# A change to a kernel

A Trainium2 kernel in Tile. Each change is traced through the code before it is run; then its result is given, and at the end why.

## The inputs

From the reference program:

~~~python
D_MODEL = 1024
BATCH = 1
SEQ = 512
DEPTH = 2
N_A_LAYERS = DEPTH // 2
N_B_LAYERS = DEPTH - N_A_LAYERS
CONV_WIDTH = 31
FOX_HEADS = 16
FOX_HEAD_DIM = D_MODEL // FOX_HEADS
MEM_LEN = 256
MEM_HEADS = 4
MEM_HEAD_DIM = D_MODEL // MEM_HEADS
D_FF = 4 * D_MODEL
Q_BLOCK = 128
RMS_EPS = 1e-6
LN_EPS = 1e-5
N_MIXERS = 2
N_HEADS = 16
HEAD_DIM = D_MODEL // N_HEADS
CONV_WIDTH_2 = 3
BRANCHES = ((128, 1), (512, 4), (2048, 16))
NUM_BUCKETS = 32
MAX_DISTANCE = 2048
D_FF_2 = ((8 * D_MODEL // 3 + 255) // 256) * 256
EPS = 1e-6
NEG_INF = -1e30
_drawn_inputs = setup_inputs
def setup_inputs(seed=0):
    out = dict(first_inputs(seed))
    for name, value in second_inputs(seed + 1).items():
        if name != "x":
            out[name + "_2"] = value
    return out
def setup_inputs(seed=0):
    import zlib
    import numpy as np
    out = dict(_drawn_inputs(seed))
    spreads = {}
    factors = {'norm_mem_g': 8.0,
     'norm_memsrc_g': 6.78,
     'conv_pw1_b': 4.607,
     'conv_ln_b': 5.295,
     'kv_norm_g': 3.771,
     'rel_bias_2': 3.053}
    for name, (base, spread) in spreads.items():
        noise = np.random.default_rng([zlib.crc32(name.encode()), seed]).standard_normal(out[name].shape)
        drawn = base * np.exp(spread * noise) if base else spread * noise
        out[name] = __import__('jax').numpy.asarray(drawn.astype(out[name].dtype))
    for name, factor in factors.items():
        out[name] = (out[name] * factor).astype(out[name].dtype)
    return out
~~~

## The kernel

This version passes the check below. Parts that the changes do not touch are left out, as marked.

~~~python
from contextlib import ExitStack
import math
import numpy as np
import concourse.bass as bass
import concourse.tile as tile
from concourse import mybir
F32 = mybir.dt.float32
F32R = mybir.dt.float32r
BF16 = mybir.dt.bfloat16
AF = mybir.ActivationFunctionType
OP = mybir.AluOpType
AX = mybir.AxisListType
P = 128
T = 512
D = 1024
KT = D // P
NT = T // P
FF1 = 4096
FF2 = 2816
TAPS = 31
BIG = 1.0e30
POOL_TAPS = 11
START_AHEAD = 2
JOBS_BEFORE, JOBS_SUMS, JOBS_SPREAD = 9, 12, 13
NORM_AT = (10, 14)
PLAN = ((8, 8), (8, 4), (8, 8), (16, 8), (16, 8), (16, 8), (8, 6), (16, 0))
PLAN_AHEAD = ((8, 8), (8, 8), (8, 8), (8, 8), (16, 8), (16, 8), (8, 6), (16, 0))
AHEAD = 8
BIAS_AHEAD = 3
FRACS = (0.4, 0.35, 0.25)
FIRST_FRACS = (0.55, 0.4, 0.05)
LAST_FRACS = (0.35, 0.4, 0.25)
GAIN_SRC = [
# ... lines 34 to 66 left out
def model_kernel(tc, a, c_mats, c_onehot, c_lnn, out):
    nc = tc.nc
    es = ExitStack()
    def pool(name, bufs=1, stack=None, **kw):
        return (stack or es).enter_context(tc.tile_pool(name=name, bufs=bufs, reuse_waits="tile", **kw))
    def matmul(*args, **kw):
        tc.keep_in_program_order(nc.tensor.matmul(*args, **kw))
    def transpose(*args):
        tc.keep_in_program_order(nc.tensor.transpose(*args))
    def pinned(ins):
        return tc.keep_in_program_order(ins)
    def drain(gen):
        for _ in gen:
            pass
    const = pool("const")
    wraw = pool("wraw")
# ... lines 83 to 85 left out
    def banks(g, s, t):
        if psum:
            psum["stack"].close()
        psum["stack"] = ExitStack()
        psum["pool"] = pool("ps", stack=psum["stack"], space=bass.MemoryType.PSUM)
        psum["bufs"] = {"g": g, "s": s, "t": t}
    def bank(tag="g"):
        return psum["pool"].tile([P, 512], F32, name="ps_" + tag, tag=tag, bufs=psum["bufs"][tag])
    banks(4, 2, 2)
    hp_all = pool("h", 16)
    mats = const.tile([P, 2 * P], F32, name="mats")
# ... lines 97 to 99 left out
    ones = const.tile([P, P], F32, name="ones")
    nc.vector.memset(ones, 1.0)
    mhalf = const.tile([P, 4], F32, name="mhalf")
    nc.vector.memset(mhalf, -0.5)
    x = [const.tile([P, T], F32, name=f"x{k}", tag=f"x{k}") for k in range(KT)]
    rows_total = sum(n for _, n in GAIN_SRC) * KT
    gcols = const.tile([P, rows_total], F32, name="gcols")
    gidx = {}
    def gain(name, i=0):
        c0 = gidx[name] + i * KT
        return gcols[:, c0 : c0 + KT]
    def load_weights(specs, nk=KT):
        raw = wraw.tile([P, KT, 256], F32, name="raw", tag="raw", bufs=3)
# ... lines 113 to 125 left out
    def split_weights(view, shape):
        slot = "ab"[turn[0] // 2 % 2]
        turn[0] += 1
        hi = wsp.tile(shape, F32R, name="whi", tag="whi" + slot, bufs=2)
        lo = wsp.tile(shape, F32R, name="wlo", tag="wlo" + slot, bufs=2)
        nc.scalar.copy(hi, view)
        nc.vector.tensor_tensor(lo, view, hi.bitcast(F32), op=OP.subtract)
        return hi, lo
    def mm3(acc, w, act, start, stop):
        matmul(acc, w[0], act[0], start=start, stop=False)
        matmul(acc, w[0], act[1], start=False, stop=False)
        matmul(acc, w[1], act[0], start=False, stop=stop)
    def prepare(specs, nk):
        raw = load_weights(specs, nk)
        return [split_weights(raw[:, 0:nk, i * P : (i + 1) * P], [P, nk, P]) for i in range(len(specs))]
    def gemm_steps(specs, acts, evac, first=False):
        nk = len(acts)
        for c in range(0, len(specs), 2):
# ... lines 144 to 153 left out
    def run(gen, n):
        for _ in range(n):
            if next(gen, StopIteration) is StopIteration:
                return
    def gemm(*args, hooks=(), **kw):
        gen = gemm_steps(*args, **kw)
        at = 0
        for step, fn in hooks:
            run(gen, step - at)
            at = step
            fn()
        drain(gen)
    def cols(src, r0=0, c0=0, n=KT):
        return [(src, r0, c0 + m * P) for m in range(n)]
    def split_into(hi, lo, src):
        nc.scalar.copy(hi, src)
        nc.vector.tensor_tensor(lo, src, hi.bitcast(F32), op=OP.subtract)
    def split_act(ap, src, tag="a"):
        hi = ap.tile([P, T], F32R, name="ahi", tag=tag)
        lo = ap.tile([P, T], F32R, name="alo", tag=tag)
        split_into(hi, lo, src)
        return hi, lo
    def gained_act(ap, src, g, tag="a"):
        hi = ap.tile([P, T], F32R, name="ahi", tag=tag)
        lo = ap.tile([P, T], F32R, name="alo", tag=tag)
        nc.scalar.activation(hi, src, AF.Identity, scale=g)
        nc.vector.scalar_tensor_tensor(lo, src, g, hi.bitcast(F32), op0=OP.mult, op1=OP.subtract)
        return hi, lo
    class Stats:
        def __init__(self, pl=const):
            self.ssq = pl.tile([P, T], F32, name="ssq", tag="ssq")
            self.pl = pl
            self.n = 0
            self.ssq2 = None
        def add(self, src, split=False):
            if self.n == 0 or (split and self.n == 1):
                dst = self.ssq if self.n == 0 else self.pl.tile([P, T], F32, name="ssq2", tag="ssq2")
                if self.n == 1:
                    self.ssq2 = dst
            else:
                dst = const.tile([P, T], F32, name="sq", tag="sq", bufs=2)
            nc.scalar.activation(dst, src, AF.Square)
            if split and self.n >= 2 and self.n % 2:
                nc.vector.tensor_tensor(self.ssq2, self.ssq2, dst, op=OP.add)
            elif self.n and dst is not self.ssq2:
                nc.gpsimd.tensor_tensor(self.ssq, self.ssq, dst, op=OP.add)
            self.n += 1
        def column_sums(self):
            b = bank("t")
            parts = [self.ssq] if self.ssq2 is None else [self.ssq, self.ssq2]
            for t in range(NT):
                for i, q in enumerate(parts):
                    matmul(
                        b[:, t : t + 1], q[:, t * P : (t + 1) * P], ones[:, 0:1], start=i == 0, stop=i == len(parts) - 1
                    )
            return b[:, 0:NT]
    def rsqrt_mean(sums, eps):
        n = sums.shape[1]
        ms = const.tile([P, n], F32, name="ms", tag=f"ms{n}", bufs=2)
        nc.vector.tensor_scalar(ms, sums, 1.0 / D, eps, op0=OP.mult, op1=OP.add)
        r = const.tile([P, n], F32, name="rtm", tag=f"rtm{n}", bufs=3)
        nc.gpsimd.tensor_tensor(r, ms, mhalf[:, 0:n], op=OP.pow)
        return r
    def across(r):
        b = bank("t")
        for t in range(NT):
            matmul(
                b[:, t * P : (t + 1) * P], r[:, t : t + 1].to_broadcast([P, P]), ident, start=True, stop=True
            )
        rb = const.tile([P, T], F32, name="rb", tag="rb", bufs=2)
        nc.scalar.copy(rb, b)
        return rb
    class Norm:
        def __init__(self, stats, eps=1e-6):
            self.stats, self.eps = stats, eps
        def sums(self):
            self.tm = rsqrt_mean(self.stats.column_sums(), self.eps)
        def spread(self):
            self.b = across(self.tm)
        def hooks(self, s0=NORM_AT[0], s1=NORM_AT[1]):
            return [(s0, self.sums), (s1, self.spread)]
# ... lines 235 to 238 left out
    grow = sp.tile([P, 5, P], F32, name="grow")
# ... lines 240 to 255 left out
    xtok = [sp.tile([P, D], F32, name="xt", tag="tok", bufs=6) for _ in range(NT)]
# ... lines 257 to 259 left out
    def gain_columns(b):
        c0 = 0 if b == 0 else 2 * KT + (b - 1) * P
        m = 2 * KT if b == 0 else min(P, rows_total - c0)
        tp = bank("t")
        transpose(tp[:, 0:m], grow[0:m, b, :], ident[0:m, 0:m])
        nc.scalar.copy(gcols[:, c0 : c0 + m], tp[:, 0:m])
    gain_columns(0)
    ssq_tok = const.tile([P, NT], F32, name="ssq_tok")
    for t in range(NT):
        junk = sp.tile([P, D], BF16, name="junk", tag="junk", bufs=1)
# ... lines 270 to 273 left out
    def normalised_column(k):
        b = bank("s")
        for t in range(NT):
            transpose(b[:, t * P : (t + 1) * P], xtok[t][:, k * P : (k + 1) * P], ident)
        h[k] = gained_act(hp_all, b, gain("norm_mix_g", 0)[:, k : k + 1])
    for l in loads[6:]:
        tc.keep_in_program_order(nc.gpsimd.dma_start(*l))
    xt2 = []
    def residual_load():
        for t in range(NT):
            xt = sp.tile([P, D], F32, name="xt", tag="tok", bufs=6)
            nc.sync.dma_start(xt, a["x"][0, t * P : (t + 1) * P, :])
            xt2.append(xt)
    def residual_column(k):
        b = bank("t")
        for t in range(NT):
            transpose(b[:, t * P : (t + 1) * P], xt2[t][:, k * P : (k + 1) * P], ident)
        nc.scalar.copy(x[k], b)
    pw1 = a["conv_pw1_w"][0]
    dw = gidx["conv_dw_w"]
    def other_gains():
        for b in range(1, 4):
            gain_columns(b)
    us, cv = [], []
    def early_gains():
        for l in loads[1:6]:
            nc.sync.dma_start(*l)
    def pointwise_pair(c, hooks=()):
        res = {}
        def evac(m, acc):
            if m == 0:
                t = cp.tile([P, T], F32, name="sg", tag="tmp", bufs=3)
                nc.scalar.activation(t, acc, AF.Sigmoid, bias=gain("conv_pw1_b", 1)[:, c : c + 1])
                res[0] = t
            else:
                nc.vector.scalar_tensor_tensor(
                    u[:, TAPS - 1 :], acc, gain("conv_pw1_b", 0)[:, c : c + 1], res[0], op0=OP.add, op1=OP.mult
                )
        u = cp.tile([P, TAPS - 1 + T], F32, name="u", tag="u", bufs=KT)
        nc.gpsimd.memset(u[:, 0 : TAPS - 1], 0.0)
        gemm([(pw1, 0, D + c * P), (pw1, 0, c * P)], h, evac, first=c == 0, hooks=hooks)
        us.append(u)
    def depthwise(c):
        u = us[c]
        def tapw(j):
            return gcols[:, dw + j * KT + c : dw + j * KT + c + 1]
# ... lines 320 to 323 left out
        pa = cp.tile([P, T], F32, name="pa", tag="pa", bufs=2)
        for j in range(TAPS - POOL_TAPS, TAPS):
            if j == TAPS - POOL_TAPS:
                nc.scalar.activation(pa, u[:, j : j + T], AF.Identity, scale=tapw(j))
            else:
                pr = cp.tile([P, T], F32, name="pr", tag="pr", bufs=2)
                nc.scalar.activation(pr, u[:, j : j + T], AF.Identity, scale=tapw(j))
                nc.gpsimd.tensor_tensor(pa, pa, pr, op=OP.add)
        v = u[:, TAPS - 1 :]
        nc.vector.tensor_tensor(v, acc, pa, op=OP.add)
        cv.append(v)
    mss = const.tile([P, 4], F32, name="mss")
    memT = []
    mtok = []
    def memory_load():
        nc.vector.memset(mss, 1.0)
        for t in range(2):
            mt = sp.tile([P, D], F32, name="mt", tag="tok", bufs=6)
            nc.sync.dma_start(mt, a["mem"][0, t * P : (t + 1) * P, :])
            junk = sp.tile([P, D], BF16, name="junk", tag="junk", bufs=1)
            pinned(nc.scalar.activation(junk, mt, AF.Square, accum_out=mss[:, t : t + 1]))
            mtok.append(mt)
        rmem = rsqrt_mean(mss, 1e-6)
        for t in range(2):
            nc.gpsimd.tensor_scalar(mtok[t], mtok[t], rmem[:, t : t + 1], 1.0, op0=OP.mult, op1=OP.mult)
    def memory_columns(k):
        b = bank("t")
        for j in range(2):
            for t in range(2):
                transpose(
                    b[:, j * 256 + t * P : j * 256 + (t + 1) * P], mtok[t][:, (k + j) * P : (k + j + 1) * P], ident
                )
        mT = cp.tile([P, 2, 256], F32, name="memT", tag="memT", bufs=4)
        nc.scalar.copy(mT, b)
        memT.append(mT)
    def memory_acts(l):
        res = []
        for k in range(KT):
            g = gain("norm_memsrc_g", l)[:, k : k + 1]
            if k % 2 == 0:
                hi = vp.tile([P, 2, 256], F32R, name="mhi", tag="mhl", bufs=8)
                lo = vp.tile([P, 2, 256], F32R, name="mlo", tag="mhl", bufs=8)
            src = memT[k // 2][:, k % 2, :]
            nc.scalar.activation(hi[:, k % 2, :], src, AF.Identity, scale=g)
            nc.vector.scalar_tensor_tensor(
                lo[:, k % 2, :], src, g, hi[:, k % 2, :].bitcast(F32), op0=OP.mult, op1=OP.subtract
            )
            res.append((hi[:, k % 2, :], lo[:, k % 2, :]))
        return res
    kv_dram = {}
    def memory_gained(l):
        res = []
        for k in range(KT):
            if k % 2 == 0:
                t = vp.tile([P, 2, 256], F32, name="mg", tag="mg", bufs=4)
            nc.scalar.activation(
                t[:, k % 2, :], memT[k // 2][:, k % 2, :], AF.Identity, scale=gain("norm_memsrc_g", l)[:, k : k + 1]
            )
            res.append(t[:, k % 2, :])
        return res
    def memory_kv(l, head, which, acts):
        src = a["mem_wk" if which == "k" else "mem_wv"][l]
        raw = load_weights([(src, 0, head * 256), (src, 0, head * 256 + P)])
# ... lines 387 to 407 left out
        st = cp.tile([P, T], F32, name="kvst", tag="kvst", bufs=2)
        nc.scalar.copy(st, b)
        dt = dram.tile([P, T], F32, name=f"kv{l}{head}{which}", tag=f"kv{l}{head}{which}")
        nc.scalar.dma_start(dt, st)
        kv_dram[l, head, which] = dt
    jobs = [(l, hd, wh) for l in range(2) for wh in "kv" for hd in range(4)]
    def memory_jobs(lo, hi):
        for i in range(lo, hi):
            l, hd, wh = jobs[i]
            memory_kv(l, hd, wh, macts[l])
    def first_columns():
        early_gains()
        for k in range(START_AHEAD):
            normalised_column(k)
# ... lines 422 to 446 left out
    for k in range(KT):
        nc.vector.scalar_tensor_tensor(cv[k], mean, -1.0 / D, cv[k], op0=OP.mult, op1=OP.add)
        st.add(cv[k], split=True)
    lnorm = Norm(st, 1e-5)
    memory_jobs(JOBS_BEFORE, JOBS_SUMS)
# ... lines 452 to 456 left out
    for k in range(KT):
        (nc.vector if k % 2 == 0 else nc.gpsimd).tensor_tensor(cv[k], cv[k], lnorm.b, op=OP.mult)
        nc.scalar.activation(
            cv[k], cv[k], AF.Silu, scale=gain("conv_ln_g")[:, k : k + 1], bias=gain("conv_ln_b")[:, k : k + 1]
# ... lines 461 to 463 left out
    def evac_pw2(m, acc):
        nc.vector.scalar_tensor_tensor(x[m], acc, gain("conv_pw2_b")[:, m : m + 1], x[m], op0=OP.add, op1=OP.add)
        st.add(x[m])
    gemm(cols(a["conv_pw2_w"][0]), h2, evac_pw2, first=True)
    start.close()
    def residual(st):
        def evac(m, acc):
            nc.vector.tensor_tensor(x[m], acc, x[m], op=OP.add)
            if st is not None:
                st.add(x[m])
        return evac
    def memory_attention(l, st):
        nrm = Norm(st)
        banks(3, 3, 2)
        with ExitStack() as s:
            ap = pool("mact", 20, s)
            mp = pool("matt", stack=s)
            h = [gained_act(hp_all, x[k], gain("norm_mem_g", l)[:, k : k + 1]) for k in range(KT)]
            wq, wo = a["mem_wq"][l], a["mem_wo"][l]
            o, qs = [], {}
            def head_q(hd):
                qs[hd] = []
                def evac(m, acc):
                    t = mp.tile([P, T], F32, name="t", tag="tmp", bufs=3)
                    nc.vector.scalar_tensor_tensor(t, acc, 1.0 / 16.0, nrm.b, op0=OP.mult, op1=OP.mult)
                    qs[hd].append(split_act(ap, t))
                return gemm_steps(cols(wq, 0, hd * 256, 2), h, evac, first=hd == 0)
            def load_kv(hd):
                kv = {}
                for wh in "kv":
                    raw = mp.tile([P, 2, 256], F32, name="kvraw", tag="kvraw", bufs=2)
                    nc.sync.dma_start(raw.rearrange("p a b -> p (a b)"), kv_dram[l, hd, wh])
                    hi = mp.tile([P, 2, 256], F32R, name="kvhi", tag="kv", bufs=8)
                    lo = mp.tile([P, 2, 256], F32R, name="kvlo", tag="kv", bufs=8)
                    split_into(hi, lo, raw)
                    kv[wh] = (hi, lo)
                return kv
            gen = head_q(0)
            run(gen, NORM_AT[0])
            nrm.sums()
            run(gen, NORM_AT[1] - NORM_AT[0])
            nrm.spread()
            drain(gen)
            for hd in range(4):
                kv = load_kv(hd)
                fill = head_q(hd + 1) if hd < 3 else gemm_steps(cols(wo), o[0:4], residual(None))
                q = qs[hd]
                es_ = []
                if hd == 0:
                    run(fill, 5)
                for half in range(2):
                    sc = bank("s")
                    for i in range(2):
                        t = half * 2 + i
                        for k in range(2):
                            act = tuple(z[:, t * P : (t + 1) * P] for z in q[k])
                            kk = tuple(z[:, k, :] for z in kv["k"])
                            mm3(sc[:, i * 256 : (i + 1) * 256], act, kk, k == 0, k == 1)
                    nm = mp.tile([P, 2], F32, name="nm", tag="nm", bufs=4)
                    nc.vector.tensor_reduce(
                        nm, sc.rearrange("p (a b) -> p a b", a=2), axis=AX.X, op=OP.max, negate=True
                    )
                    e = mp.tile([P, T], F32, name="e", tag="e", bufs=3)
                    sm = mp.tile([P, 2], F32, name="sm", tag="sm", bufs=4)
                    for i in range(2):
                        nc.scalar.activation(
                            e[:, i * 256 : (i + 1) * 256], sc[:, i * 256 : (i + 1) * 256], AF.Exp,
                            bias=nm[:, i : i + 1], accum_out=sm[:, i : i + 1],
                        )
                    rs = mp.tile([P, 2], F32, name="rs", tag="rs", bufs=4)
                    nc.vector.reciprocal(rs, sm)
                    for i in range(2):
                        ev = e[:, i * 256 : (i + 1) * 256]
                        nc.gpsimd.tensor_scalar(ev, ev, rs[:, i : i + 1], 1.0, op0=OP.mult, op1=OP.mult)
                    es_.append(e)
                run(fill, 8 if hd else 6)
                pts = []
                for j in range(2):
                    pt = bank("t")
                    for t in range(NT):
                        c0 = (t % 2) * 256 + j * P
                        transpose(pt[:, t * P : (t + 1) * P], es_[t // 2][:, c0 : c0 + P], ident)
                    hi = mp.tile([P, T], F32R, name="phi", tag="p", bufs=4)
                    lo = mp.tile([P, T], F32R, name="plo", tag="p", bufs=4)
                    split_into(hi, lo, pt)
                    pts.append((hi, lo))
                run(fill, 8 if hd else 5)
                for m in range(2):
                    po = bank("s")
                    for j in range(2):
                        w = tuple(z[:, j, m * P : (m + 1) * P] for z in kv["v"])
                        mm3(po, w, pts[j], j == 0, j == 1)
                    o.append(split_act(ap, po))
                drain(fill)
            st2 = Stats()
            gemm(cols(wo, 4 * P), o[4:8], residual(st2), first=True)
        return st2
    def ff_sqrelu(l, st, last=None):
        nrm = Norm(st)
        with ExitStack() as s:
            ap = pool("fact", 22, s)
            fp = pool("fftmp", stack=s)
            h = [gained_act(hp_all, x[k], gain("norm_ff_g", l)[:, k : k + 1]) for k in range(KT)]
            st2 = Stats()
            for hc in range(FF1 // D):
                hid = []
                def evac(m, acc, hid=hid):
                    t = fp.tile([P, T], F32, name="t", tag="t", bufs=4)
                    nc.vector.scalar_tensor_tensor(t, acc, 0.0, nrm.b, op0=OP.max, op1=OP.mult)
                    u = fp.tile([P, T], F32, name="u", tag="u", bufs=4)
                    nc.scalar.activation(u, t, AF.Square)
                    hid.append(split_act(ap, u))
                gemm(cols(a["ff_w1"][l], 0, hc * D), h, evac, first=hc == 0, hooks=nrm.hooks() if hc == 0 else ())
                final = hc == FF1 // D - 1
                gemm(
                    cols(a["ff_w2"][l], hc * D, 0), hid, (last or residual(st2)) if final else residual(None), first=True
                )
        return st2
    def swiglu(l, st, last=None, finish=None):
        nrm = Norm(st)
        banks(4, 2, 2)
        with ExitStack() as s:
            ap = pool("gact", 22, s)
            fp = pool("gtmp", stack=s)
            h = [gained_act(hp_all, x[k], gain("ffn_norm_2", l)[:, k : k + 1]) for k in range(KT)]
            st2 = Stats()
            wg, wu, wd = a["ffn_w_gate_2"][l], a["ffn_w_up_2"][l], a["ffn_w_down_2"][l]
            m0 = 0
            for n in (8, 8, 6):
                hid = []
                for j in range(n):
                    c = (m0 + j) * P
                    res = {}
                    def evac(m, acc, res=res, hid=hid):
                        if m == 0:
                            t = fp.tile([P, T], F32, name="t", tag="t", bufs=4)
                            nc.vector.tensor_tensor(t, acc, nrm.b, op=OP.mult)
                            g = fp.tile([P, T], F32, name="g", tag="g", bufs=4)
                            nc.scalar.activation(g, t, AF.Silu)
                            nc.gpsimd.tensor_tensor(g, g, nrm.b, op=OP.mult)
                            res[0] = g
                        else:
                            u = fp.tile([P, T], F32, name="u", tag="u", bufs=4)
                            nc.vector.tensor_tensor(u, acc, res[0], op=OP.mult)
                            hid.append(split_act(ap, u))
                    first = m0 + j == 0
                    gemm([(wg, 0, c), (wu, 0, c)], h, evac, first=first, hooks=nrm.hooks() if first else ())
                final = m0 + n == FF2 // P
                n_cols = 6 if final and finish else KT
                gemm(cols(wd, m0 * P, 0, n_cols), hid, (last or residual(st2)) if final else residual(None), first=True)
                if n_cols < KT:
                    finish(cols(wd, m0 * P, n_cols * P, KT - n_cols), hid)
                m0 += n
        return st2
    def heads_attention(specs, fold, h, nrm, bias_of, hp, wo, prologue, ahead=0):
        banks(2, 3, 3)
        o, qk, vg = [], {}, {}
        halves = [slice(0, 64), slice(64, 128)]
        pieces = []
        def tick():
            if pieces:
                pieces.pop(0)[1]()
        def flush(owner):
            while any(key == owner for key, fn in pieces):
                tick()
        def parts_of(owner, view, nk, width, f, cuts, pl, tag):
            w = []
            def gained(v, k0, n):
                ins = nc.gpsimd.tensor_tensor(
                    v, v, f[:, k0 : k0 + n].unsqueeze(2).to_broadcast([P, n, width]), op=OP.mult
                )
                if owner[1] > 0:
                    pinned(ins)
            def high(v, k0, n):
                if not w:
                    w.append(pl.tile([P, nk, width], F32R, name="whi", tag="whi" + tag, bufs=2))
                    w.append(pl.tile([P, nk, width], F32R, name="wlo", tag="wlo" + tag, bufs=2))
                nc.scalar.copy(w[0][:, k0 : k0 + n, :], v)
            def low(v, k0, n):
                nc.vector.tensor_tensor(
                    w[1][:, k0 : k0 + n, :], v, w[0][:, k0 : k0 + n, :].bitcast(F32), op=OP.subtract
                )
            n = nk // cuts
            for k0 in range(0, nk, n):
                v = view[:, k0 : k0 + n, :]
                for fn in (gained, high, low) if f is not None else (high, low):
                    pieces.append((owner, lambda fn=fn, v=v, k0=k0: fn(v, k0, n)))
            return w
        class KeysQueries:
            def __init__(self, pair):
                self.pair, self.at, self.w = pair, 0, {}
                self.raw = load_weights(
                    [(specs[z][0], 0, specs[z][1] + pair * P) for z in "kq"]
                )
                qk[pair] = {}
                self.weights(0)
            def weights(self, m):
                f = None if fold is None else fold["kq"[m]]
                self.w[m] = parts_of(
                    ("kq", self.pair, m), self.raw[:, :, m * P : (m + 1) * P], KT, P, f, 2, wsp, "a"
                )
            def evac(self, m, acc):
                t = hp.tile([P, T], F32, name="t", tag="tmp", bufs=3)
                nc.vector.scalar_tensor_tensor(t, acc, 1.0 if m == 0 else -0.125, nrm.b, op0=OP.mult, op1=OP.mult)
                hi = hp.tile([P, 2, T], F32R, name="qk", tag=("kh", "q")[m], bufs=(1, 2)[m])
                lo = hi if m else hp.tile([P, T], F32R, name="kl", tag="kl", bufs=1)
                for e in range(2):
                    own, other = halves[e], halves[1 - e]
                    nc.scalar.copy(hi[own, e, :], t[own, :])
                    dst = hi[other, e, :] if m else lo[own, :]
                    nc.vector.tensor_tensor(dst, t[own, :], hi[own, e, :].bitcast(F32), op=OP.subtract)
                if m == 0:
                    for e in range(2):
                        nc.vector.tensor_copy(hi[halves[1 - e], e, :], hi[halves[e], e, :].bitcast(F32))
                qk[self.pair][m] = (hi, lo)
            def products(self):
                if self.pair == 0:
                    self.weights(1)
                    order = [(m, k) for k in range(KT) for m in range(2)]
                else:
                    order = [(m, k) for m in range(2) for k in range(KT)]
                acc = {}
                for m, k in order:
                    if m not in acc:
                        flush(("kq", self.pair, m))
                        acc[m] = bank("g")
                    mm3(acc[m], (self.w[m][0][:, k, :], self.w[m][1][:, k, :]), h[k], k == 0, k == KT - 1)
                    if k == KT - 1:
                        self.evac(m, acc[m])
                    yield
        kqs = {}
        def kq_run(pair, n):
            for _ in range(n):
                kq = kqs[pair][0]
                run(kqs[pair][1], 1)
                kq.at += 1
                if kq.at == (16 if pair == 0 else 8) and pair < 7:
                    nxt = KeysQueries(pair + 1)
                    kqs[pair + 1] = (nxt, nxt.products())
                if kq.at == 16 and pair < 7:
                    kqs[pair + 1][0].weights(1)
                tick()
        def v_steps(grp):
            vg[grp] = []
            c0 = specs["v"][1] + grp * 256
            raw = load_weights([(specs["v"][0], 0, c0), (specs["v"][0], 0, c0 + P)])
            w = []
            for j in range(2):
                f = None if fold is None else fold["v"][:, 4 * j : 4 * j + 4]
                w.append(parts_of(("v", grp), raw[:, 4 * j : 4 * j + 4, :], 4, 256, f, 2, wsp, "b"))
            def products():
                flush(("v", grp))
                for tt in range(2):
                    b = bank("g")
                    for t2 in range(2):
                        t = tt * 2 + t2
                        for k in range(KT):
                            wv = tuple(z[:, k % 4, :] for z in w[k // 4])
                            act = tuple(z[:, t * P : (t + 1) * P] for z in h[k])
                            mm3(b[:, t2 * 256 : (t2 + 1) * 256], act, wv, k == 0, k == KT - 1)
                            if t2 == 1 and k == KT - 1:
                                evac(tt, b)
                            if k % 2 == 1:
                                yield
            def evac(tt, b):
                vt = hp.tile([P, 2, 256], F32, name="vt", tag="tmp", bufs=3)
                for i in range(2):
                    nc.scalar.activation(
                        vt[:, i, :], b[:, i * 256 : (i + 1) * 256], AF.Identity,
                        scale=nrm.tm[:, tt * 2 + i : tt * 2 + i + 1],
                    )
                    v = hp.tile([P, 4, P], F32R, name="v", tag="v", bufs=8)
                    src = vt[:, i, :].rearrange("p (h f) -> p h f", h=4)
                    nc.scalar.copy(v[:, :, 0:64], src)
                    nc.vector.tensor_tensor(v[:, :, 64:128], src, v[:, :, 0:64].bitcast(F32), op=OP.subtract)
                    vg[grp].append(v)
            return products()
        class Output:
            def __init__(self, grp):
                self.grp, self.w = grp, {}
                self.raw = wraw.tile([P, 2, D], F32, name="raw", tag="raw", bufs=3)
                nc.sync.dma_start(
                    self.raw, wo[2 * grp * P : 2 * (grp + 1) * P, :].rearrange("(k p) n -> p k n", p=P)
                )
            def weights(self, j):
                if j not in self.w:
                    self.w[j] = parts_of(
                        ("w", self.grp, j), self.raw[:, :, j * 512 : (j + 1) * 512], 2, 512, None, 2, wsp,
                        "a" if self.grp == 3 else "b",
                    )
            def product(self, acc, m, k):
                j, c = m // 4, m % 4 * P
                flush(("w", self.grp, j))
                mm3(acc, tuple(z[:, k, c : c + P] for z in self.w[j]), o[2 * self.grp + k], k == 0, k == 1)
            def steps(self):
                for m in range(KT):
                    acc = bank("g")
                    for k in range(2):
                        self.product(acc, m, k)
                        if k == 1:
                            nc.vector.tensor_tensor(x[m], acc, x[m], op=OP.add)
                        yield
            def last(self, st):
                evac = residual(st)
                for c in range(0, KT, 4):
                    acc = [bank("ggss"[i]) for i in range(4)]
                    for k in range(2):
                        for i in range(4):
                            self.product(acc[i], c + i, k)
                            if k == 1:
                                evac(c + i, acc[i])
        biases, bias_fns = {}, {}
        def bias_early(head):
            if head not in biases:
                biases[head] = {}
                bias_fns[head] = bias_of(head)
            i = (3, 2, 0, 1)[len(biases[head])]
            biases[head][i] = bias_fns[head](i)
        def scores(head):
            pair, e = divmod(head, 2)
            sm = hp.tile([P, NT], F32, name="sm", tag="sm", bufs=3)
            mx = hp.tile([P, NT], F32, name="mx", tag="mx", bufs=3)
            rs = hp.tile([P, NT], F32, name="rs", tag="rs", bufs=3)
            sall = hp.tile([P, 10 * P], F32, name="sall", tag="s", bufs=1)
            pr = [None] * NT
            half = None
            parts = []
            for i in (3, 2, 0, 1):
                n = (i + 1) * P
                if i == 0:
                    sc = half[:, 3 * P :]
                else:
                    sc = bank("s")
                    if i == 2:
                        half = sc
                    sc = sc[:, 0:n]
                qq = qk[pair][1][0][:, e, i * P : (i + 1) * P]
                matmul(sc, qq, qk[pair][0][0][:, e, 0:n], start=True, stop=False)
                matmul(sc, qq[halves[e]], qk[pair][0][1][halves[e], 0:n], start=False, stop=True)
                parts.append((i, sc))
            for n, (i, sc) in enumerate(parts):
                if n + BIAS_AHEAD < NT:
                    bias_early(head)
                elif head < 15:
                    bias_early(head + 1)
                s = sall[:, P * i * (i + 1) // 2 : P * (i + 1) * (i + 2) // 2]
                nc.vector.tensor_tensor_reduce(
                    s, sc, biases[head][i], 1.0, 3.0e38, op0=OP.add, op1=OP.min, accum_out=mx[:, i : i + 1]
                )
                nc.scalar.activation(s, s, AF.Exp, scale=-1.0, bias=mx[:, i : i + 1], accum_out=sm[:, i : i + 1])
                nc.vector.reciprocal(rs[:, i : i + 1], sm[:, i : i + 1])
                pinned(nc.gpsimd.tensor_scalar(s, s, rs[:, i : i + 1], 1.0, op0=OP.mult, op1=OP.mult))
                pr[i] = s
            return pr
        def transposed(pr):
            pts = []
            for js in ((0,), (1, 3), (2,)):
                b = bank("t")
                off = 0
                where = {}
                for j in js:
                    where[j] = off
                    for i in range(j, NT):
                        transpose(b[:, off : off + P], pr[i][:, j * P : (j + 1) * P], ident)
                        off += P
                hi = hp.tile([P, T], F32R, name="phi", tag="p", bufs=6)
                lo = hp.tile([P, T], F32R, name="plo", tag="p", bufs=6)
                split_into(hi[:, 0:off], lo[:, 0:off], b[:, 0:off])
                for j in js:
                    pts.append((j, where[j], hi, lo))
            return pts
        ots = {}
        def values(head, pts):
            pair, e = divmod(head, 2)
            po = bank("t")
            for idx, (j, off, hi, lo) in enumerate(pts):
                n = T - j * P
                vw = vg[pair // 2][j][:, (pair % 2) * 2 + e, :]
                matmul(po[:, j * P :], vw, hi[:, off : off + n], start=idx == 0, stop=False)
                matmul(po[:, j * P :], vw, lo[:, off : off + n], start=False, stop=idx == 3)
            if e == 0:
                ots[pair] = hp.tile([P, T], F32, name="ot", tag="ot", bufs=1)
            ot = ots[pair]
            lowp = hp.tile([P, T], F32, name="lowp", tag="tmp", bufs=3)
            nc.scalar.copy(lowp[0:64, :], po[64:128, :])
            nc.vector.tensor_tensor(ot[64 * e : 64 * e + 64, :], po[0:64, :], lowp[0:64, :], op=OP.add)
            if e == 1:
                hl = hp.tile([P, 2, T], F32R, name="o", tag="o", bufs=5)
                split_into(hl[:, 0, :], hl[:, 1, :], ot)
                o.append((hl[:, 0, :], hl[:, 1, :]))
        first = KeysQueries(0)
        kqs[0] = (first, first.products())
        stream = ["v0", "v1", "v2", "w0", "v3", "w1", "w2"]
        todo = [key for key in stream for _ in range(16)]
        live = {"v0": v_steps(0)}
        outs = {}
        def begin(key):
            kind, grp = key[0], int(key[1])
            if kind == "v":
                live[key] = v_steps(grp)
                return
            if grp not in outs:
                outs[grp] = Output(grp)
                live[key] = outs[grp].steps()
        def stream_run(n):
            for _ in range(n):
                key = todo.pop(0)
                run(live[key], 1)
                left = todo.count(key)
                nxt = todo[left] if left < len(todo) else "w3"
                if key[0] == "w" and nxt[0] == "w" and left == 8:
                    begin(nxt)
                    outs[int(nxt[1])].weights(0)
                if left == 0:
                    if nxt not in live:
                        begin(nxt)
                    if nxt[0] == "w":
                        for j in range(2):
                            outs[int(nxt[1])].weights(j)
                tick()
        prologue(lambda n: kq_run(0, n), stream_run)
        pend = None
        for i in range(BIAS_AHEAD):
            bias_early(0)
        for pair in range(8):
            n, late = (PLAN_AHEAD if ahead else PLAN)[pair]
            seq = [lambda: stream_run(1)] * (n - late)
            if pair < 7:
                seq = seq + [lambda pair=pair: kq_run(pair + 1, 1)] * 16
            seq = seq + [lambda: stream_run(1)] * late
            total = len(seq)
            done = 0
            for e in range(2):
                head = pair * 2 + e
                pr = scores(head)
                fr = (FIRST_FRACS if head == 0 else FRACS) if pair < 7 else LAST_FRACS
                for part in range(3):
                    goal = int(round(total * (e + sum(fr[: part + 1])) / 2))
                    for fn in seq[done:goal]:
                        fn()
                    done = goal
                    if part == 0 and pend is not None:
                        values(*pend)
                        pend = None
                    if part == 1:
                        pend = (head, transposed(pr))
        st = Stats()
        values(*pend)
        for fn in seq[done:]:
            fn()
        outs[3].last(st)
        turn[0] = 2
        return st
    def fox(st):
        nrm = Norm(st)
        wkv = a["kvf_w"]
        with ExitStack() as s:
            hp = pool("xatt", stack=s)
            h = [split_act(hp_all, x[k]) for k in range(KT)]
            gk = gain("kv_norm_g")
            fr = hp.tile([P, KT, 16], F32, name="fr", tag="fr")
            nc.gpsimd.dma_start(fr, wkv[:, 2 * D : 2 * D + 16].rearrange("(k p) n -> p k n", p=P))
            fb = hp.tile([P, 16], F32, name="fb", tag="fb")
            nc.gpsimd.dma_start(fb, a["fgate_b"].unsqueeze(0).to_broadcast([P, 16]))
            nc.gpsimd.tensor_tensor(fr, fr, gk.unsqueeze(2).to_broadcast([P, KT, 16]), op=OP.mult)
            fw = hp.tile([P, KT, 64], F32R, name="fw", tag="p", bufs=6)
            nc.vector.memset(fw.bitcast(F32), 0.0)
            nc.scalar.copy(fw[:, :, 0:16], fr)
            nc.vector.tensor_tensor(fw[:, :, 32:48], fr, fw[:, :, 0:16].bitcast(F32), op=OP.subtract)
            W = NT * 16
            g = {}
            def small(name):
                return hp.tile([P, W], F32, name=name, tag=name)
            def gate_products():
                b = bank("s")
                for k in range(KT):
                    matmul(b[0:64, :], fw[:, k, :], h[k][0], start=k == 0, stop=False)
                    matmul(b[0:64, :], fw[:, k, :], h[k][1], start=False, stop=k == KT - 1)
                zl = hp.tile([16, T], F32, name="zl", tag="tmp", bufs=3)
                nc.scalar.copy(zl, b[32:48, :])
                z = hp.tile([16, T], F32, name="z", tag="tmp", bufs=3)
                nc.vector.tensor_tensor(z, b[0:16, :], zl, op=OP.add)
                g["z"] = z
# ... lines 947 to 981 left out
            def sums_to_rows():
                b = bank("s")
                for t in range(NT):
                    transpose(b[0:16, t * P : (t + 1) * P], g["ctm"][:, t * 16 : (t + 1) * 16], ident)
                cfm = hp.tile([16, T], F32, name="cfm", tag="tmp", bufs=3)
                nc.vector.tensor_copy(cfm, b[0:16, :])
                g["cd"] = dram.tile([16, T], F32, name="cd", tag="cd")
                nc.sync.dma_start(g["cd"], cfm)
# ... lines 990 to 1003 left out
            def bias_of(head):
                cb = hp.tile([P, T], F32, name="cb", tag="cb", bufs=2)
                nc.sync.dma_start(cb, g["cd"][head : head + 1, :].to_broadcast([P, T]))
                def bias(i):
                    n = (i + 1) * P
                    dt = hp.tile([P, T], F32, name="dt", tag="dt", bufs=3)
                    nc.scalar.activation(
                        dt[:, 0:n], cb[:, 0:n], AF.Identity, bias=g["nctm"][:, i * 16 + head : i * 16 + head + 1]
                    )
                    pinned(nc.gpsimd.affine_select(
                        dt[:, n - P : n], dt[:, n - P : n], pattern=[[-1, P]], compare_op=OP.is_ge, fill=BIG,
                        base=0, channel_multiplier=1,
                    ))
                    return dt[:, 0:n]
                return bias
            return heads_attention(
                {"k": (wkv, 0), "v": (wkv, D), "q": (a["fox_wq"][0], 0)},
                {"k": gk, "v": gk, "q": gain("norm_mix_g", 1)}, h, nrm, bias_of, hp, a["fox_wo"][0], prologue, AHEAD
            )
    def dilated_bias():
        with ExitStack() as s:
            gp = pool("dbias", stack=s)
            oh = gp.tile([32, 640], F32, name="oh")
            nc.gpsimd.dma_start(oh, c_onehot)
            ln = gp.tile([16, 640], F32, name="ln")
            nc.gpsimd.dma_start(ln, c_lnn)
            rbias = gp.tile([32, 16], F32, name="rbias")
            nc.gpsimd.dma_start(rbias, a["rel_bias_2"])
            gt = gp.tile([16, 640], F32, name="gt")
            for c0, n in ((0, 512), (512, 128)):
                b = bank("t")
                matmul(b[0:16, 0:n], rbias, oh[:, c0 : c0 + n], start=True, stop=True)
                nc.vector.tensor_tensor(gt[:, c0 : c0 + n], b[0:16, 0:n], ln[:, c0 : c0 + n], op=OP.add)
            gd = dram.tile([16, P, 640], F32, name="gd", tag="gd")
            nc.gpsimd.dma_start(gd, gt.unsqueeze(1).to_broadcast([16, P, 640]))
        return gd
    def dilated(st, gd):
        nrm = Norm(st)
        w = a["attn_w_qkv_2"][0]
        with ExitStack() as s:
            hp = pool("datt", stack=s)
            h = [gained_act(hp_all, x[k], gain("mix_norm_2", 1)[:, k : k + 1]) for k in range(KT)]
            def prologue(kq, v):
                kq(8)
                nrm.sums()
                kq(6)
                nrm.spread()
                kq(2)
                v(16)
            def bias_of(head):
                tb = hp.tile([P, T], F32, name="tb", tag="tb", bufs=3)
                row = gd[head, 0:1, 127:639]
                skew = bass.AP(tensor=row.tensor, offset=row.offset, ap=[[639, P], [1, T]])
                nc.sync.dma_start(tb, skew)
                return lambda i: tb[:, 384 - P * i : 512]
            return heads_attention(
                {"q": (w, 0), "k": (w, D), "v": (w, 2 * D)}, None, h, nrm, bias_of, hp, a["attn_w_out_2"][0], prologue
            )
    st = memory_attention(0, st)
# ... lines 1063 to 1067 left out
    def last1(m, acc):
        nc.vector.tensor_tensor(x[m], acc, x[m], op=OP.add)
        st_a.add(x[m])
        nc.vector.tensor_scalar(x[m], x[m], gain("final_norm_g")[:, m : m + 1], None, op0=OP.mult)
        st_b.add(x[m])
    ff_sqrelu(1, st, last1)
    r = {}
    def sums_12():
        r1 = rsqrt_mean(st_a.column_sums(), 1e-6)
        ms = const.tile([P, NT], F32, name="ms", tag="ms4", bufs=2)
        nc.vector.tensor_tensor(ms, r1, r1, op=OP.mult)
        nc.vector.tensor_tensor(ms, st_b.column_sums(), ms, op=OP.mult)
        r2 = rsqrt_mean(ms, 1e-6)
        r["r1"] = r1
        r["r12"] = const.tile([P, NT], F32, name="r12")
        nc.vector.tensor_tensor(r["r12"], r1, r2, op=OP.mult)
    def spread_12():
        r["b12"] = across(r["r12"])
    with ExitStack() as s:
# ... lines 1087 to 1093 left out
        def pair_cu(c, hooks=()):
            res = {}
            def evac(m, acc):
                t = cp.tile([P, T], F32, name="t", tag="tmp", bufs=6)
                nc.vector.tensor_tensor(t, acc, r["b12"], op=OP.mult)
                res[m] = t
            gemm([(w, 0, D + c * P), (w, 0, 2 * D + c * P)], h, evac, first=c == 0, hooks=hooks)
            z = cp.tile([P, T + 2], F32, name="z", tag="z", bufs=3)
            nc.gpsimd.memset(z[:, 0:2], 0.0)
            nc.gpsimd.tensor_tensor(z[:, 2:], res[0], res[1], op=OP.mult)
            y = cp.tile([P, T], F32, name="y", tag="y", bufs=4)
            def tapw(j):
                return gcols[:, ck + j * KT + c : ck + j * KT + c + 1]
# ... lines 1107 to 1110 left out
        def evac_b(m, acc):
            t = cp.tile([P, T], F32, name="tb", tag="tmp", bufs=6)
            nc.vector.tensor_tensor(t, acc, r["b12"], op=OP.mult)
            bres[m] = t
        for c in range(0, KT, 2):
            pair_cu(c, hooks=[(8, sums_12), (13, spread_12)] if c == 0 else ())
            if c == 0:
                rb1 = across(r["r1"])
                for k in range(KT):
                    nc.gpsimd.tensor_tensor(x[k], x[k], rb1, op=OP.mult)
            pair_cu(c + 1)
            gemm(cols(w, 0, c * P, 2), h, evac_b)
# ... lines 1123 to 1125 left out
        st = Stats()
        gemm(cols(a["conv_w_out_2"][0]), hid, residual(st), first=True)
    bnd.close()
    gd = dilated_bias()
# ... lines 1130 to 1132 left out
    def last2(m, acc):
        nc.vector.tensor_tensor(x[m], acc, x[m], op=OP.add)
        st_f.add(x[m])
        nc.scalar.activation(x[m], x[m], AF.Identity, scale=gain("final_norm_2")[:, m : m + 1])
    def finish(specs, acts):
# ... lines 1138 to 1140 left out
        sq = [const.tile([P, T], F32, name="sq", tag="sq", bufs=2) for _ in range(2)]
        rf = {}
        def products(half, i):
            tok = slice(half * 256, half * 256 + 256)
            m = KT - 2 + i
            for k in range(n):
                mm3(acc[i][:, tok], (w[i][0][:, k, :], w[i][1][:, k, :]), tuple(z[:, tok] for z in acts[k]), k == 0, k == n - 1)
            nc.vector.tensor_tensor(x[m][:, tok], acc[i][:, tok], x[m][:, tok], op=OP.add)
            nc.scalar.activation(sq[i][:, tok], x[m][:, tok], AF.Square)
            nc.scalar.activation(x[m][:, tok], x[m][:, tok], AF.Identity, scale=gain("final_norm_2")[:, m : m + 1])
        def scale(half):
            b = bank("t")
            for t in range(2 * half, 2 * half + 2):
                for i, q in enumerate([st_f.ssq] + sq):
                    matmul(b[:, t : t + 1], q[:, t * P : (t + 1) * P], ones[:, 0:1], start=i == 0, stop=i == 2)
            rf[half] = rsqrt_mean(b[:, 2 * half : 2 * half + 2], 1e-6)
        def tokens(half):
            for t in range(2 * half, 2 * half + 2):
                for j in range(2):
# ... lines 1160 to 1162 left out
                    y = hp_all.tile([P, T], F32, name="y", tag="a")
# ... lines 1164 to 1180 left out
_INS = [
# ... lines 1182 to 1187 left out
_CONSTS = ["c_mats", "c_onehot", "c_lnn"]
def kernel(**inputs):
    import concourse.bacc as bacc
    from concourse.bass_utils import run_bass_kernel_spmd
    nc = bacc.Bacc("TRN2", target_bir_lowering=False, num_devices=1)
    arrays, args = {}, {}
    data = [(n, np.ascontiguousarray(inputs[n])) for n in _INS] + list(zip(_CONSTS, shape_constants()))
    for name, arr in data:
        arrays[f"in_{name}"] = np.ascontiguousarray(arr)
        args[name] = nc.dram_tensor(
            f"in_{name}", arr.shape, mybir.dt.from_np(arr.dtype), kind="ExternalInput"
        ).ap()
    out = nc.dram_tensor("out_0", (1, T, D), F32, kind="ExternalOutput").ap()
    with tile.TileContext(nc, schedule_with_timeline_sim=True) as tc:
        model_kernel(tc, args, args["c_mats"], args["c_onehot"], args["c_lnn"], out)
    r = run_bass_kernel_spmd(nc, [arrays], core_ids=[0])
    return r.results[0]["out_0"]
~~~

## The check

Each version is built for the chip and then run in the instruction-level simulator with its race detector on. The run must end, and the outputs must be finite and agree with the reference within bounds. A version can fail by a data race, a semaphore race, a deadlock, NaN or inf, wrong values, a read of memory that it has not written, or a refusal by the build. The simulator fills memory that was never written with NaN and refuses most reads of bytes that still belong to an earlier tile. Tile gives a tile its slot at its first write; tiles of one tag take their slots in the order in which the code first writes them, while other ready work may be reordered; a deadlock over slots is found when the kernel is built.

## Change 1, to the kernel above

~~~diff
--- before.py
+++ after.py
@@ -619,6 +619,9 @@
         banks(2, 3, 3)
         o, qk, vg = [], {}, {}
         halves = [slice(0, 64), slice(64, 128)]
+        klz = hp.tile([P, 2, T], F32R, name="klz", tag="klz", bufs=1)
+        for e in range(2):
+            nc.gpsimd.memset(klz[halves[1 - e], e, :].bitcast(F32), 0.0)
         pieces = []
         def tick():
             if pieces:
@@ -666,11 +669,11 @@
                 t = hp.tile([P, T], F32, name="t", tag="tmp", bufs=3)
                 nc.vector.scalar_tensor_tensor(t, acc, 1.0 if m == 0 else -0.125, nrm.b, op0=OP.mult, op1=OP.mult)
                 hi = hp.tile([P, 2, T], F32R, name="qk", tag=("kh", "q")[m], bufs=(1, 2)[m])
-                lo = hi if m else hp.tile([P, T], F32R, name="kl", tag="kl", bufs=1)
+                lo = hi if m else klz
                 for e in range(2):
                     own, other = halves[e], halves[1 - e]
                     nc.scalar.copy(hi[own, e, :], t[own, :])
-                    dst = hi[other, e, :] if m else lo[own, :]
+                    dst = hi[other, e, :] if m else lo[own, e, :]
                     nc.vector.tensor_tensor(dst, t[own, :], hi[own, e, :].bitcast(F32), op=OP.subtract)
                 if m == 0:
                     for e in range(2):
@@ -799,7 +802,7 @@
                     sc = sc[:, 0:n]
                 qq = qk[pair][1][0][:, e, i * P : (i + 1) * P]
                 matmul(sc, qq, qk[pair][0][0][:, e, 0:n], start=True, stop=False)
-                matmul(sc, qq[halves[e]], qk[pair][0][1][halves[e], 0:n], start=False, stop=True)
+                matmul(sc, qq, qk[pair][0][1][:, e, 0:n], start=False, stop=True)
                 parts.append((i, sc))
             for n, (i, sc) in enumerate(parts):
                 if n + BIAS_AHEAD < NT:
~~~

### Trace

1. Hunks in order.
- Hunk 1: new tile `klz` [128, 2, 512] F32R, pool `hp`, tag "klz", bufs=1, made once per `heads_attention`; two GpSimd memsets through `.bitcast(F32)`.
- Hunk 2: for m == 0, `lo` is `klz` instead of a per-pair tile of tag "kl" [128, 512]; the write goes to `lo[own, e, :]`.
- Hunk 3: the second score matmul takes full `qq` and `klz[:, e, 0:n]`; K goes from 64 to 128. PSUM tag "s" and the flags are unchanged.

2. Memsets by hand. e=0 zeroes `klz[64:128, 0, :]`; e=1 zeroes `klz[0:64, 1, :]`. Both write SBUF, start on a quadrant boundary, and write disjoint bytes without reading. GpSimd has no cross-core read hazard here.

3. Is every byte read also written? `evac` with m=0 writes `klz[0:64, 0, :]` (e=0) and `klz[64:128, 1, :]` (e=1), all 512 columns. With step 2, all four quarters are covered. `scores(0)` follows `prologue`, whose `kq` runs include `evac(0, ...)` of pair 0; the lookup `qk[pair][0]` requires that entry. No unwritten read arises.

4. Values. For e=0, `qq` holds q_hi on partitions 0:64 and q_lo on 64:128 (`dst = hi[other, e, :]`). The new product is q_hi·k_lo + q_lo·0. For e=1, q_hi sits on 64:128 against k_lo there, and q_lo on 0:64 meets zeros. q_lo is finite, so both equal the old `qq[halves[e]]` product. `start=False, stop=True` still adds on the columns just written with `start=True`.

5. Reuse of one tile across pairs. The old "kl" slot had bufs=1, so pair p+1's write waited for release. Now one tile is overwritten, so program order must put pair p+1's write after `scores(2p+1)`. For pair ≥ 1 the order is m=0 first, so the key `evac` falls in kq step 8. `scores(2p+1)` is issued when `done = round(total/2)`.
- PLAN (8,8): 16 kq then 8 stream, total 24, done=12. Twelve kq steps would include step 8, a conflict with the passing code's "kh" bufs=1.

6. Resolving that count. `kq_run(pair + 1, 1)`: `run` advances one step per call, and the generator yields after `evac`. The lambdas run `kq_run(pair+1)`, so step 8 evacuates keys of pair p+1 before `scores(2p+1)` is traced. In the old code this made new tiles `kh` and `kl`, stored in `qk[p+1]`, while `scores(2p+1)` read `qk[p]`. With bufs=1 the new tile's first write waits for release of the old one, which comes after the matmuls of `scores(2p+1)`. Matmuls are pinned in program order, but the ScalarE and VectorE evac instructions are not pinned, so they may be deferred past those matmuls. PSUM "g" has 2 banks: key acc held, query acc in steps 9–12 takes the second. No cycle results. The old code therefore relied on slot waiting to protect pair p's keys.

7. The new code at the same point. `klz` is one tile, and dependences follow trace order: the write `lo[own, e, :]` for pair p+1 is traced before `scores(2p+1)`, so those matmuls become read-after-write on it and would read k_lo of pair p+1. That write reads `hi[own, e, :]` of the new `kh` tile, written by `nc.scalar.copy(hi[own, e, :], t[own, :])`.

8. Following the chain, pair 0, fox (PLAN_AHEAD[0] = (8,8), total 24). In e=0: goals round(6.6)=7, round(11.4)=11, 12. Step 8 falls in part 1, so pair 1's key evac is traced before `scores(1)`.
- `kh`(pair 1) first write needs the single "kh" slot, released after all readers of `kh`(pair 0).
- Readers include `matmul(sc, qq, qk[0][0][0][:, 1, 0:n], start=True)` for i = 3, 2, 0, 1 in `scores(1)`.
- The second matmul for i=3 reads `klz[:, 1, 0:512]`, and waits on the subtract writing `klz[64:128, 1, :]` for pair 1.
- That subtract waits on the `kh`(pair 1) copy.
- The first matmul for i=2 reads `kh`(pair 0) and is pinned by `keep_in_program_order` behind the i=3 second matmul.
The loop is closed: release of `kh`(0) needs matmul i=2, which needs matmul i=3 second, which needs the `klz` write, which needs the slot.

9. Remaining places. Space grows 2 KiB per partition (4096 against 2048 bytes); the total cannot be formed. The F32R tile written through an F32 view matches the form of `nc.vector.memset(fw.bitcast(F32), 0.0)`, though on GpSimd; the Trainium skill does not say whether that is refused. The fox `prologue` is left out, but it precedes the loop and does not move step 8.

10. Weighing. The slot cycle of step 8 holds on every schedule and should be found at build. Wrong k_lo for odd heads (step 7) could only show if the run got that far. A space or operand refusal is possible but unshown. The forecast is a deadlock over the "kh" slot.

Verdict before the run: it deadlocks (chance of passing: 4 in 100).

### Result

The version deadlocked.

~~~text
DeadlockException: Deadlock detected!
Tile raw_6992 (needed by I-6993, InstDMACopy from kernel.py::120) is waiting for a slot of tag 'raw' (without tag= or offset=, a tile's tag is its name) of pool 'wraw' (bufs=3); all of that tag's slots are held by raw_6320, raw_6545, raw_6661.
Tile cb_6572 (needed by I-6573, InstDMACopy from kernel.py::1009) is waiting for a slot of tag 'cb' (without tag= or offset=, a tile's tag is its name) of pool 'xatt' (bufs=2); all of that tag's slots are held by cb_6257, cb_6392.
Tile qk_6313 (needed by I-6314, InstTensorCopy from kernel.py::675) is waiting for a slot of tag 'kh' of pool 'xatt' (bufs=1); all of that tag's slots are held by qk_5964.
Tile dt_6383 (needed by I-6384, InstActivation from kernel.py::1013) is waiting for a slot of tag 'dt' (without tag= or offset=, a tile's tag is its name) of pool 'xatt' (bufs=3); all of that tag's slots are held by dt_6259, dt_6268, dt_6277.
If the tiles on a line above must be live at the same time, raise bufs= for their tag or give some of them another tag.
  line 1204, in kernel: with tile.TileContext(nc, schedule_with_timeline_sim=True) as tc:
~~~

## Trying a fix

Steps 7 and 8 already found this fault. The message's `qk_6313`, needed by I-6314 at line 675 (`nc.scalar.copy`), waits for the one "kh" slot, held by `qk_5964`. The single `klz` closes that loop. Each pair needs its own zero-padded low tile.

~~~diff
--- before.py
+++ after.py
@@ -620,7 +620,4 @@
         o, qk, vg = [], {}, {}
         halves = [slice(0, 64), slice(64, 128)]
-        klz = hp.tile([P, 2, T], F32R, name="klz", tag="klz", bufs=1)
-        for e in range(2):
-            nc.gpsimd.memset(klz[halves[1 - e], e, :].bitcast(F32), 0.0)
         pieces = []
         def tick():
@@ -670,5 +667,5 @@
                 nc.vector.scalar_tensor_tensor(t, acc, 1.0 if m == 0 else -0.125, nrm.b, op0=OP.mult, op1=OP.mult)
                 hi = hp.tile([P, 2, T], F32R, name="qk", tag=("kh", "q")[m], bufs=(1, 2)[m])
-                lo = hi if m else klz
+                lo = hi if m else hp.tile([P, 2, T], F32R, name="kl", tag="kl", bufs=1)
                 for e in range(2):
                     own, other = halves[e], halves[1 - e]
@@ -679,4 +676,5 @@
                     for e in range(2):
                         nc.vector.tensor_copy(hi[halves[1 - e], e, :], hi[halves[e], e, :].bitcast(F32))
+                        nc.gpsimd.memset(lo[halves[1 - e], e, :].bitcast(F32), 0.0)
                 qk[self.pair][m] = (hi, lo)
             def products(self):
~~~

The matmuls of `scores(2p+1)` read pair p's own "kl" tile, and pair p+1's subtract waits for its release, as in the passing kernel. Two memsets per pair fill the other quarters, so no byte is unwritten. They are unpinned and can be deferred. Space stays at the change's 4 KiB per partition, 2 KiB above the passing kernel; the total cannot be formed, and that is the main risk, with a refusal of the GpSimd memset second. Chance of passing: 84 in 100.

The patched version passed the check.

The pass bears out the cause: the patch cures the fault for the check, with each pair's low keys in a tile of their own; it was not run on a chip. The full 128-partition product of hunk 3 stays. Given up is zeroing once per `heads_attention`: two memsets now run for each pair. The forecast's doubts over space and the GpSimd memset did not come true. No other place needs mending.

## Why change 1 failed

A tile made once takes its dependences from the order in which the code issues its accesses, while a tile made per pair leaves each reader tied to its own pair's writes. The deadlock message names the "kh" slot but not `klz`; that the wait runs through `klz` follows from the code, and the patch that passed bears it out. Before the change, `scores` read the old pair's own "kl" tile through `qk[pair]`, so it never waited on the next `evac`.

On a chip. The build stops while the instructions are being ordered, so no program exists and nothing reaches a chip.

The trace in hindsight. Step 8 decided it: its goals 7, 11 and 12 and its cycle through the "kh" slot recount correctly. One phrase in step 6 is false: "key acc held". The accumulator's only reader in `evac` is the `scalar_tensor_tensor` into `t`, so the "tmp" tile `t` stays live during the slot wait, not the PSUM bank. Step 4's claim that both products equal the old one is false for heads 1, 3, ..., 13, whose matmul is ordered behind the next pair's write into `klz`, as step 7 found; and the "conflict" of step 5 is none in the first kernel, as step 6 showed. Step 3's claim about the `kq` runs in `prologue` rested on left-out lines for `fox`, backed by the `qk[pair][0]` lookup. The patched version settles both doubts of step 9 for the build: its "kl" also takes 4096 bytes per partition, and it uses the same GpSimd memset through `.bitcast(F32)`.

To carry over. When a per-trip tile in a pipelined loop becomes one tile made outside the loop, check whether the next trip's write is issued before the current trip's last read. If it is, that read is ordered behind the new write and would take the next trip's value. Follow the write's inputs as well: if one of them needs a slot of a tag whose slots are all taken, and the slot it waits for is freed only after that read, the build deadlocks.
